# A change to a kernel

A Trainium2 kernel in raw Bass. Each change is traced through the code before it is run; then its result is given, and at the end why.

## The inputs

From the reference program:

~~~python
D_MODEL = 1024
BATCH = 1
SEQ = 256
DEPTH = 2
GRID_W = 64
CTX_LEN = 256
HEAD_DIM = 64
ROPE_BASE = 10000.0
NORM_EPS = 1e-6
GN_EPS = 1e-5
NEG_INF = -1e30
NA_HEADS = D_MODEL // HEAD_DIM // 2
NA_ROWS = 8
NA_COLS = 16
RET_HEADS = D_MODEL // HEAD_DIM // 2
RET_CHUNK = 128
W_A = NA_HEADS * HEAD_DIM
W_B = RET_HEADS * HEAD_DIM
AB_SPLITS = (W_A, 2 * W_A, 3 * W_A, 3 * W_A + W_B, 3 * W_A + 2 * W_B, 3 * W_A + 3 * W_B)
AB_IN = 3 * W_A + 4 * W_B
AB_OUT = W_A + W_B
SWA_Q_HEADS = D_MODEL // HEAD_DIM
SWA_KV_HEADS = 4
SWA_WINDOW = 128
SWA_Q_W = SWA_Q_HEADS * HEAD_DIM
SWA_KV_W = SWA_KV_HEADS * HEAD_DIM
SWA_IN = SWA_Q_W + 2 * SWA_KV_W
SWA_OUT = SWA_Q_W
PEER_HEADS = 8
PEER_KEYS = 128
PEER_EXPERTS = PEER_KEYS * PEER_KEYS
PEER_TOPK = 16
PEER_QDIM = 256
PEER_BLOCK = 128
kernel_name = 'hybrid_na_retention_swa_peer'
_drawn_inputs = setup_inputs
def setup_inputs(seed: int = 0) -> dict:
    key = jax.random.key(seed)
    ks = jax.random.split(key, 24)
    f32 = jnp.float32
    n_even = (DEPTH + 1) // 2
    n_odd = DEPTH // 2
    nrm = lambda k, shape, s: jax.random.normal(k, shape, f32) * s
    base_decay = jnp.log(-jnp.log1p(-jnp.power(2.0, -5.0 - jnp.arange(RET_HEADS, dtype=f32))))
    return {
        'x': nrm(ks[0], (BATCH, SEQ, D_MODEL), 1.0),
        'c': nrm(ks[1], (BATCH, D_MODEL), 1.0),
        'ctx': nrm(ks[2], (BATCH, CTX_LEN, D_MODEL), 1.0),
        'c_ctx': nrm(ks[3], (D_MODEL,), 1.0),
        'mod_w': nrm(ks[4], (DEPTH, D_MODEL, 6 * D_MODEL), D_MODEL ** -0.5),
        'mod_b': nrm(ks[5], (DEPTH, 6 * D_MODEL), 0.02),
        'norm1_g': 1.0 + nrm(ks[6], (DEPTH, D_MODEL), 0.02),
        'norm2_g': 1.0 + nrm(ks[7], (DEPTH, D_MODEL), 0.02),
        'ab_w_in': nrm(ks[8], (n_even, D_MODEL, AB_IN), D_MODEL ** -0.5),
        'ab_w_out': nrm(ks[9], (n_even, AB_OUT, D_MODEL), AB_OUT ** -0.5),
        'na_q_norm': 1.0 + nrm(ks[10], (n_even, HEAD_DIM), 0.02),
        'na_k_norm': 1.0 + nrm(ks[11], (n_even, HEAD_DIM), 0.02),
        'na_rpb': nrm(ks[12], (n_even, NA_HEADS, 2 * NA_ROWS - 1, 2 * NA_COLS - 1), 0.1),
        'ret_log_decay': base_decay[None, None, :] + nrm(ks[13], (n_even, 2, RET_HEADS), 0.05),
        'swa_w_in': nrm(ks[14], (n_odd, D_MODEL, SWA_IN), D_MODEL ** -0.5),
        'swa_w_out': nrm(ks[15], (n_odd, SWA_OUT, D_MODEL), SWA_OUT ** -0.5),
        'swa_q_norm': 1.0 + nrm(ks[16], (n_odd, HEAD_DIM), 0.02),
        'swa_k_norm': 1.0 + nrm(ks[17], (n_odd, HEAD_DIM), 0.02),
        'swa_sink': nrm(ks[18], (n_odd, SWA_Q_HEADS), 0.5),
        'peer_w_q': nrm(ks[19], (DEPTH, D_MODEL, PEER_HEADS * PEER_QDIM), D_MODEL ** -0.5),
        'peer_sub_keys': nrm(ks[20], (DEPTH, PEER_HEADS, 2, PEER_KEYS, PEER_QDIM // 2), (PEER_QDIM // 2) ** -0.5),
        'peer_u': nrm(ks[21], (DEPTH, PEER_EXPERTS, D_MODEL), D_MODEL ** -0.5),
        'peer_v': nrm(ks[22], (DEPTH, PEER_EXPERTS, D_MODEL), 0.5),
    }
def setup_inputs(seed=0):
    import zlib
    import numpy as np
    out = dict(_drawn_inputs(seed))
    spreads = {}
    factors = {'na_q_norm': 5.492,
     'na_k_norm': 4.765,
     'na_rpb': 3.386,
     'swa_q_norm': 8.0,
     'swa_k_norm': 8.0,
     'swa_sink': 8.0}
    for name, (base, spread) in spreads.items():
        noise = np.random.default_rng([zlib.crc32(name.encode()), seed]).standard_normal(out[name].shape)
        drawn = base * np.exp(spread * noise) if base else spread * noise
        out[name] = __import__('jax').numpy.asarray(drawn.astype(out[name].dtype))
    for name, factor in factors.items():
        out[name] = (out[name] * factor).astype(out[name].dtype)
    return out
~~~

## The kernel

This version passes the check below. Parts that the changes do not touch are left out, as marked.

~~~python
from contextlib import ExitStack
import numpy as np
import concourse.bass as bass
from concourse import mybir
ALU = mybir.AluOpType
ACT = mybir.ActivationFunctionType
AX = mybir.AxisListType.X
F32 = mybir.dt.float32
U32 = mybir.dt.uint32
P = 128
D = 1024
KC = D // P
TOK = 256
NT = 2 * TOK // P
HD = 64
GRID_W = 64
NA_ROWS, NA_COLS = 8, 16
WINDOW = 128
NEG = -1e30
LOWEST = -3.4e38
HEADS0 = 8
HEADS1, KV1 = 16, 4
BLK = 512
NW = 3
PH = 8
TOPK = 16
NU = 8
NV = 4
NR = 4
T_ID = 0
T_ROPE = T_ID + P
T_DIST = T_ROPE + 2 * 96
T_MASK = T_DIST + 2 * TOK
T_IOTA = T_MASK + 2 * TOK
T_END = T_IOTA + TOPK
def constant_table():
    t = np.zeros((P, T_END), np.float32)
    t[:, T_ID:T_ID + P] = np.eye(P)
    tok = np.arange(TOK)
    nf = HD // 4
    inv = np.power(10000.0, -np.arange(nf) / nf)
    ang = np.concatenate([(tok // GRID_W)[:, None] * inv, (tok % GRID_W)[:, None] * inv], axis=1)
    rope = np.concatenate([np.cos(ang), -np.sin(ang), np.sin(ang)], axis=1)
    t[:, T_ROPE:T_DIST] = rope.reshape(2, P, 96).transpose(1, 0, 2).reshape(P, 192)
    i, j = np.arange(TOK)[None, :], np.arange(TOK)[:, None]
    t[:, T_DIST:T_MASK] = (i - j).reshape(2, P, TOK).transpose(1, 0, 2).reshape(P, 2 * TOK)
    out = np.abs(i - j) > WINDOW
    t[:, T_MASK:T_IOTA] = np.where(out, NEG, 0.0).reshape(2, P, TOK).transpose(1, 0, 2).reshape(P, 2 * TOK)
    t[:, T_IOTA:] = np.arange(TOPK)
    return t
def bias_places():
    rows = TOK // GRID_W
    kr = min(NA_ROWS, rows)
    t = np.arange(TOK)
    r, c = t // GRID_W, t % GRID_W
    r0 = np.clip(r - kr // 2, 0, rows - kr)
    c0 = np.clip(c - NA_COLS // 2, 0, GRID_W - NA_COLS)
    dr = r[None, :] - r[:, None] + NA_ROWS - 1
    dc = c[None, :] - c[:, None] + NA_COLS - 1
    inside = ((r[None] >= r0[:, None]) & (r[None] < r0[:, None] + kr)
              & (c[None] >= c0[:, None]) & (c[None] < c0[:, None] + NA_COLS))
    return dr, np.where(inside, dc, 2 * NA_COLS - 1)
def spread(costs, first, last):
    total, at, out = sum(costs), 0.0, []
    for c in costs:
        out.append(first + int(at / total * (last - first)))
        at += c
    return out
def backbone(nc, a, out):
    with ExitStack() as ctx:
        def sb(name, shape, dt=F32):
            return ctx.enter_context(nc.sbuf_tensor(name, shape, dt))
        def sem(name):
            return ctx.enter_context(nc.semaphore(name))
        PASS = [(0, [2, 3]), (0, [0, 1]), (1, [0]), (1, [1])]
        NORM = [(0, [2, 3]), (0, [0, 1]), (1, [2, 3]), (1, [0]), (1, [1])]
        KIND0 = ["q", "k", "v", "rq", "rk", "rv", "gate"]
        UNITS, U_OF = [], []
        for l, tl in NORM:
# ... lines 80 to 87 left out
        NORMED, TURNED = ("q", "k", "kv"), ("q", "k", "kv", "rq", "rk")
        normed = [sum(u[3] in NORMED for u in UNITS[:n]) for n in range(len(UNITS) + 1)]
        turned = [sum(u[3] in TURNED for u in UNITS[:n]) for n in range(len(UNITS) + 1)]
        ITEMS, I_OF = [], []
# ... lines 92 to 95 left out
        XN_OF = np.cumsum([0] + [len(tl) for _, tl in NORM]).tolist()
        T_OF = np.cumsum([0] + [len(tl) for _, tl in PASS]).tolist()
        TILE = [(l, t) for l, tl in PASS for t in tl]
        RET = [0, HEADS0, 3 * HEADS0]
        RMS = {k: n for n, k in enumerate([("n1", 0), ("n2", 0), ("n1", 1), ("n2", 1), ("n1", 2), ("n1", 3),
                                           ("n1", 4), ("n2", 2), ("n2", 3)])}
        ROW = {k: n for n, k in enumerate([(p, w) for p in range(4) for w in ("g1", "g2", "A2", "sh2")
                                           if (p, w) != (3, "g2")])}
        VEC = {"g1": 2, "sh2": 3, "A2": 4, "g2": 5}
        X = sb("resid", [P, NT, D])
        W = sb("wring", [P, NW, 2048])
        G2 = sb("g2_rows", [P, 2, D])
        TB = sb("table", [P, T_END])
        VC = sb("vec_cols", [P, P])
        MC = [sb(f"mod_cols{l}", [P, 48, 2]) for l in range(2)]
        SC = sb("silu_c", [P, 2, KC])
        gains = sb("gains", [P, 4, HD])
        LG = sb("log_gamma", [P, 4, 16])
# ... lines 114 to 118 left out
        TOPV = sb("top_vals", [P, 3, 16, TOPK])
        TOPI = sb("top_idx", [P, 3, 16, TOPK], U32)
        spare = sb("spare", [P, 2, P])
        IDX = sb("idx", [P, NR, TOPK], U32)
        BEST = sb("best", [P, NR, TOPK])
        EXPS = sb("exps", [P, NR, TOPK])
        EZ = sb("exp_sum", [P, 3, NR])
        ri = sb("route_idx", [P, 3, TOPK], U32)
        rf = sb("route_idx_f", [P, 4, TOPK])
        rc = sb("route_cand", [P, 2, TOPK * TOPK])
        av_ = sb("act_w", [P, 3, 2, TOPK])
        diag = sb("diag", [P, NV, P])
        TMP = sb("tmp", [P, 512])
        UB = sb("u_rows", [P, NU, D])
        VB = sb("v_rows", [P, NV, D])
        H2 = sb("h2", [P, 3, D])
        AR = sb("arena", [P, 18432])
        PS = ctx.enter_context(nc.psum_tensor("ps", [P, 8, 512], F32))
        ident = TB[:, T_ID:T_ID + P]
        def view(a0, n, pattern, **k):
            return AR[:, a0:a0 + n].rearrange(pattern, **k)
        QA = view(0, 2048, "p (w c n) -> p w c n", w=2, c=4)
        KA = view(2048, 4096, "p (w c n) -> p w c n", w=2, c=4)
        VA = view(6144, 4096, "p (w t n) -> p w t n", w=2, t=NT)
        SK = view(0, 2048, "p (h n) -> p h n", h=16)
# ... lines 144 to 146 left out
        O = view(10240, 2048, "p (t n) -> p t n", t=2)
        XN = O
        HT = view(12288, 2048, "p (k n) -> p k n", k=KC)
        M0 = 14336
        SQ = view(M0, 1024, "p (b n) -> p b n", b=2)
        QN = view(M0 + 1024, 1024, "p (b n) -> p b n", b=2)
        T1, T2 = AR[:, M0 + 2048:M0 + 2560], AR[:, M0 + 2560:M0 + 3072]
        PB = view(M0, 1024, "p (b n) -> p b n", b=2)
        PT = view(M0 + 1024, 1024, "p (b k n) -> p b k n", b=2, k=4)
        NB = view(M0 + 3072, 1024, "p (b t n) -> p b t n", b=2, t=2)
        ST = view(M0, 2048, "p (b w n) -> p b w n", b=2, w=2)
        DC = view(M0 + 2048, 1024, "p (w n) -> p w n", w=2)
        DT = view(M0 + 3072, 1024, "p (w n) -> p w n", w=2)
        OC = view(M0, 1024, "p (t n) -> p t n", t=2)
        G1 = AR[:, M0:M0 + 1024]
        YT = view(M0 + 1024, 1024, "p (b n) -> p b n", b=2)
        ROWS2 = view(M0 + 2048, 2048, "p (w n) -> p w n", w=2)
        MR = AR[0:2, M0 + 2048:M0 + 3072].rearrange("p (b n) -> p b n", b=2)
        QTB = view(M0, 512, "p (b n) -> p b n", b=2)
# ... lines 166 to 182 left out
        pq_mm, pq_ev, ps_mm, tp_done = sem("pq_mm"), sem("pq_ev"), sem("ps_mm"), sem("tp_done")
        routed, exps_done = sem("routed"), sem("exps_done")
        u_in = [sem(f"u_in{i}") for i in range(NU)]
        v_in = [sem(f"v_in{i}") for i in range(NV)]
        u_dot, act_done, w_ready = sem("u_dot"), sem("gelu_done"), sem("w_ready")
        dg_ready, v_used, tile_added, st_out = sem("diag_ready"), sem("v_used"), sem("tile_added"), sem("st_out")
        blocks = []
        def group(kind, l, n, b, split, freed):
            for half in range(2):
                blocks.append(((kind, n, b, half), kind, l, b, split, half, freed[half]))
        for n in range(12):
            group("mod", 0, 0, n, "C", [(mod_mm, 2 * n + 1), (mod_mm, 2 * n + 2)])
        def in_groups(j):
            u0, u1 = U_OF[j]
            for g in dict.fromkeys(UNITS[u][1] for u in range(u0, u1)):
                last = max(u for u in range(u0, u1) if UNITS[u][1] == g)
                group("in", NORM[j][0], j, g, "K", [(pr_half, last + 1), (pr_mm, last + 1)])
        def out_groups(p):
            nt, o0 = len(PASS[p][1]), 2 * T_OF[p]
            for b in range(2):
                group("out", PASS[p][0], p, b, "K", [(op_half, o0 + nt * (b + 1)), (op_mm, o0 + nt * (b + 1))])
            for b in range(4):
                group("wq", PASS[p][0], p, b, "C", [(pq_mm, 16 * p + 4 * b + 2), (pq_mm, 16 * p + 4 * b + 4)])
# ... lines 206 to 216 left out
        def w_wait(eng, key):
            n = place[key]
            eng.wait_ge(w_in[n % NW], 16 * (n // NW + 1))
            return W[:, n % NW, :]
        def c_norm(j):
            return [2.0] + [0.5 * len(NORM[j][1])] * 4
        def c_proj(j):
            u0, u1 = U_OF[j]
            return [7.2] * (u1 - u0) + [0.5] * 2
        def c_attn(p):
            i0, i1 = I_OF[p]
            return [2.9] * (i1 - i0) + [1.0] * 2
        def c_ret(p):
            return [4.0] * (HEADS0 + 1) + [2.0]
        def c_out(p):
            nt = len(PASS[p][1])
            return [1.8] + [0.5] * (2 * nt) + [6.8] * (2 * nt)
        def c_prep(p):
            nt = len(PASS[p][1])
            return [1.8] * 3 + [2.5] + [0.5] * (2 * nt) + [1.95 * nt] * 16 + [0.5]
        def table_of(*parts):
            out = {}
            for costs, first, last in parts:
                for s in spread(costs, first, last):
                    out[s] = out.get(s, 0) + 1
            return out
        S1 = TOPK * 8
        c1 = c_norm(1) + c_proj(1) + c_attn(1) + c_ret(1) + c_out(1) + c_prep(1)
        c3 = c_attn(3) + c_out(3) + c_prep(3)
        WINDOWS = [(0, 4), (4, 6)]
        READY = [3 + 1 + 2 * len(tl) + 5 for _, tl in PASS]
        BESIDE = {0: table_of((c_prep(0)[READY[0]:], 1, 19), (c1, 19, 14 * TOPK + 8),
                              ([3.4] * 24 + [1.0], 2 * S1, 3 * S1), (c_norm(2) + c_proj(2), 3 * S1, 3 * S1 + 24),
                              (c_norm(3) + c_proj(3), 3 * S1 + 26, 4 * S1 - 10)),
                  4: table_of((c_prep(2)[READY[2]:], 4 * S1 + 1, 4 * S1 + 13), (c3, 4 * S1 + 13, 4 * S1 + 6 * TOPK + 8))}
        def chain(*steps):
            for s in steps:
                yield from s
        def ready(p, steps):
            for _ in range(READY[p]):
                next(steps)
            return steps
        def steps_at(T0, slot, steps):
            for _ in range(BESIDE[T0].get(slot, 0)):
                next(steps)
        block = ctx.enter_context(nc.Block())
        @block.sync
        def _(sp):
            sp.dma_start(TB[:, :], a["table"]).then_inc(ld_tab, 16)
            sm = W[:, 2, :]
            sp.dma_start(sm[0:96, 0:P], a["mod_b"].rearrange("l (j p) -> (l j) p", p=P)).then_inc(ld_row, 16)
            sp.dma_start(sm[96:112, 0:P], a["norm1_g"].rearrange("l (j p) -> (l j) p", p=P)).then_inc(ld_row, 16)
            sp.dma_start(sm[112:128, 0:P], a["norm2_g"].rearrange("l (j p) -> (l j) p", p=P)).then_inc(ld_row, 16)
            sp.dma_start(sm[0:8, P:2 * P], a["c"].rearrange("b (j p) -> (b j) p", p=P)).then_inc(ld_row, 16)
            sp.dma_start(sm[8:16, P:2 * P], a["c_ctx"].rearrange("(j p) -> j p", p=P)).then_inc(ld_row, 16)
            src = {"mod": lambda l: a["mod_w"][l], "in": lambda l: (a["ab_w_in"], a["swa_w_in"])[l][0],
                   "out": lambda l: (a["ab_w_out"], a["swa_w_out"])[l][0], "wq": lambda l: a["peer_w_q"][l]}
            for n, (_, kind, l, b, split, half, _) in enumerate(blocks):
                if n == 2:
                    sp.wait_ge(setup_t, 2)
                if n >= NW:
                    sp.wait_ge(*blocks[n - NW][6])
                w = src[kind](l)
                if split == "K":
                    w = w[half * 512:(half + 1) * 512, b * BLK:(b + 1) * BLK]
                else:
                    w = w[:, b * BLK + half * 256:b * BLK + (half + 1) * 256]
                cols = 512 if split == "K" else 256
                sp.dma_start(W[:, n % NW, :].rearrange("p (k n) -> p k n", n=cols),
                             w.rearrange("(k p) n -> p k n", p=P)).then_inc(w_in[n % NW], 16)
            sp.wait_ge(tile_added, len(TILE))
            sp.dma_start(out.rearrange("b (t p) d -> p (b t) d", p=P), X[:, 0:2, :]).then_inc(st_out, 16)
            sp.wait_ge(st_out, 16)
        @block.gpsimd
        def _(pool):
            def gather(table, g, j, ring, nring, landed):
                nc.gpsimd.indirect_dma_start(
                    out=ring[:, j % nring, :], out_offset=None, in_=table,
                    in_offset=bass.IndirectOffsetOnAxis(ap=IDX[:, g % NR, j:j + 1], axis=0))\
                    .then_inc(landed[j % nring], 16)
            for T0, T1_ in WINDOWS:
                l = TILE[T0][0]
                for g in range(8 * T0, 8 * T1_ + 1):
                    if g < 8 * T1_:
                        pool.wait_ge(routed, g + 1)
                    for j in range(TOPK):
                        if g < 8 * T1_:
                            if TOPK * g + j >= NU:
                                pool.wait_ge(u_dot, TOPK * g + j - NU + 1)
                            gather(a[f"peer_u{l}"], g, j, UB, NU, u_in)
                        if g > 8 * T0:
                            if TOPK * (g - 1) + j >= NV:
                                pool.wait_ge(v_used, TOPK * (g - 1) + j - NV + 1)
                            gather(a[f"peer_v{l}"], g - 1, j, VB, NV, v_in)
        @block.tensor
        def _(pe):
            def turn(dst, src, n=P):
                return nc.tensor.transpose(dst, src, ident[0:n, 0:n])
            def ada(l):
                for b in range(12):
                    for half in range(2):
                        w = w_wait(pe, ("mod", l, b, half)).rearrange("p (k n) -> p k n", n=256)
                        for k in range(KC):
                            mm = nc.tensor.matmul(PS[0:2, b % 2, half * 256:(half + 1) * 256], SC[:, :, k], w[:, k, :],
                                                  start=k == 0, stop=k == KC - 1)
                        mm.then_inc(mod_mm, 1)
                        if half == 0 and b >= 1:
                            mod_turn(l, b - 1)
                        yield
                mod_turn(l, 11)
                yield
            def mod_turn(l, b):
                if l == 1 and b == 0:
                    pe.wait_ge(row_ev, ROW[1, "sh2"] + 1)
                pe.wait_ge(mod_row, 12 * l + b + 1)
                for jj in range(4):
                    j = 4 * b + jj
                    mm = turn(PS[:, 5, 2 * j:2 * j + 2], MR[:, b % 2, jj * P:(jj + 1) * P], 2)
                mm.then_inc(mod_tr, 1)
            def row(p, which):
                l, tl = PASS[p]
                c, v, n = tl[0] // 2, VEC[which], ROW[p, which]
                pe.wait_ge(mc_done, l + 1)
                if n:
                    pe.wait_ge(row_ev, n)
                for k in range(KC):
                    mm = nc.tensor.matmul(PS[:, 4 + k // 4, (k % 4) * P:(k % 4 + 1) * P],
                                          MC[l][:, v * KC + k, c:c + 1].broadcast_to([P, P]), ident, start=True, stop=True)
                mm.then_inc(row_mm, 1)
            def norm1(j):
                yield
                tl = NORM[j][1]
                nt = len(tl)
                pe.wait_ge(n1_xn, XN_OF[j + 1])
                pe.wait_ge(*[(mc_done, 1), (tp_done, 16), (tp_done, 32), (pr_ev, turned[U_OF[2][1]]),
                             (pr_ev, turned[U_OF[3][1]])][j])
                for m in range(4):
                    u = 4 * j + m
                    if m >= 2:
                        pe.wait_ge(n1_ev, u - 1)
                    for kk in range(2):
                        for e in range(nt):
                            mm = turn(PS[:, 2 + m % 2, (kk * nt + e) * P:(kk * nt + e + 1) * P],
# ... lines 360 to 362 left out
            def proj(j):
# ... lines 364 to 368 left out
                for u in range(u0, u1 + 2):
# ... lines 370 to 379 left out
                    m = u - 2
                    if m >= u0 and UNITS[m][3] in TURNED:
                        n = turned[m]
                        pe.wait_ge(pr_qn, n + 1)
# ... lines 384 to 491 left out
                    for half in range(2):
                        w = w_wait(pe, ("out", p, b, half)).rearrange("p (k n) -> p k n", n=512)
                        for k in range(4):
                            mm = nc.tensor.matmul(PS[:, u % 2, :], HT[:, 4 * half + k, (t % 2) * P:(t % 2 + 1) * P], w[:, k, :],
                                                  start=half + k == 0, stop=half + k == 4)
                        mm.then_inc((op_half, op_mm)[half], 1)
                    yield
            def prep(p):
                l, tl = PASS[p]
                nt, t0 = len(tl), T_OF[p]
                for which in ("g2", "A2", "sh2"):
                    if (p, which) in ROW:
                        row(p, which)
                    yield
                yield
                pe.wait_ge(op_x, 2 * (t0 + nt))
                for n in range(2 * nt):
                    t, q = t0 + n // 2, n % 2
                    pe.wait_ge(n2_h, t + 1)
                    if n >= 2:
                        pe.wait_ge(n2_ev, 2 * t0 + n - 1)
                    for c in range(4):
                        mm = turn(PS[:, 2 + n % 2, c * P:(c + 1) * P], H2[:, t % 3, (4 * q + c) * P:(4 * q + c + 1) * P])
                    mm.then_inc(n2_tr, 1)
                    yield
                pe.wait_ge(n2_ev, 2 * (t0 + nt))
                pe.wait_ge(sk_in, 16 * min(p + 1, 3))
                lo = (tl[0] % 2) * P
                for hp in range(17):
                    if hp < 16:
                        n = 16 * p + hp
                        w = w_wait(pe, ("wq", p, hp // 4, hp % 4 // 2)).rearrange("p (k n) -> p k n", n=256)
                        if hp >= 2:
                            pe.wait_ge(pq_ev, n - 1)
                        for k in range(KC):
                            mm = nc.tensor.matmul(PS[:, hp % 2, 0:nt * P], w[:, k, (hp % 2) * P:(hp % 2 + 1) * P],
                                                  HT[:, k, lo:lo + nt * P], start=k == 0, stop=k == KC - 1)
                        mm.then_inc(pq_mm, 1)
                    if hp >= 1:
                        m = hp - 1
                        pe.wait_ge(pq_ev, 16 * p + m + 1)
                        if m >= 2:
                            pe.wait_ge(tp_done, 16 * p + m - 1)
                        for e in range(nt):
                            mm = nc.tensor.matmul(PS[:, 2 + m % 2, e * P:(e + 1) * P], QTB[:, m % 2, e * P:(e + 1) * P],
                                                  SK[:, m, :], start=True, stop=True)
                        mm.then_inc(ps_mm, 1)
                    yield
            def gathers(T0, T1_, steps):
                for slot in range(S1 * T0, S1 * T1_ + TOPK):
                    steps_at(T0, slot, steps)
                    s = slot - TOPK
                    if s < S1 * T0:
                        continue
                    if s % S1 == 0 and s:
                        pe.wait_ge(tile_added, s // S1)
                    j = s % TOPK
                    pe.wait_ge(v_in[j % NV], 16 * (s // NV + 1))
                    pe.wait_ge(dg_ready, s + 1)
                    for e in range(2):
                        mm = nc.tensor.matmul(PS[:, 6 + e, :], diag[:, j % NV, :], VB[:, j % NV, e * 512:(e + 1) * 512],
                                              start=s % S1 == 0, stop=s % S1 == S1 - 1, skip_group_check=True)
                    mm.then_inc(v_used, 1)
                assert next(steps, "end") == "end"
            pe.wait_ge(ld_tab, 16)
            pe.wait_ge(ld_row, 80)
            turn(PS[:, 6, 0:P], W[:, 2, 0:P]).then_inc(setup_t, 1)
            turn(PS[:, 7, 0:16], W[0:16, 2, P:2 * P], 16).then_inc(setup_t, 1)
            pe.wait_ge(setup_sc, 1)
            for _ in chain(ada(0), norm1(0), proj(0), attn(0), ret(0), outp(0)):
                pass
            rest = ready(0, prep(0))
            gathers(0, 4, chain(rest, norm1(1), proj(1), attn(1), ret(1), outp(1), prep(1),
                                ada(1), norm1(2), proj(2), norm1(3), proj(3)))
            for _ in chain(norm1(4), proj(4), attn(2), outp(2)):
                pass
            rest = ready(2, prep(2))
            gathers(4, 6, chain(rest, attn(3), outp(3), prep(3)))
        @block.scalar
        def _(act):
            def load_bias(h):
                act.dma_start(NB[:, h % 2, :, :], a["nab"][h].rearrange("(t p) n -> p t n", p=P)).then_inc(nb_in[h % 2], 16)
            def root(which, n, tl):
                act.wait_ge(n_ms, RMS[which, n] + 1)
                lo, hi = tl[0], tl[-1] + 1
                nc.scalar.activation(st[:, 2, lo:hi], st[:, 1, lo:hi], ACT.Sqrt).then_inc(n_rt, 1)
            def ada(l):
                for n in range(25):
                    b = n // 2
                    if n % 2:
                        act.wait_ge(mod_mm, 24 * l + n + 1)
                        if b >= 2:
                            act.wait_ge(mod_tr, 12 * l + b - 1)
                        nc.scalar.activation(MR[:, b % 2, :], PS[0:2, b % 2, :], ACT.Copy).then_inc(mod_row, 1)
                    yield
            def norm1(j):
                l, tl = NORM[j]
                root("n1", j, tl)
                act.wait_ge(n_rs, RMS["n1", j] + 1)
                for t in tl:
                    nc.scalar.activation(XN[:, t % 2, :], X[:, t, :], ACT.Copy, scale=st[:, 3, t:t + 1]).then_inc(n1_xn, 1)
                yield
                for m in range(4):
                    yield
            def proj(j):
                u0, u1 = U_OF[j]
                for u in range(u0, u1 + 2):
                    if u < u1 and UNITS[u][3] in NORMED:
                        n = normed[u]
                        wd = 256 if UNITS[u][3] == "kv" else 512
                        act.wait_ge(pr_mm, u + 1)
                        if n >= 2:
                            act.wait_ge(pr_ms, n - 1)
                        if UNITS[u][0] == 1 and turned[u] >= 2:
                            act.wait_ge(pr_qn, turned[u] - 1)
                        nc.scalar.activation(SQ[:, n % 2, 0:wd], PS[:, (0, 1, 4)[u % 3], 0:wd], ACT.Square).then_inc(pr_sq, 1)
                    m = u - 1
                    if u0 <= m < u1 and UNITS[m][3] in NORMED:
                        n = normed[m]
                        act.wait_ge(pr_ms, n + 1)
                        nc.scalar.activation(nst[:, n % 2, 1, :], nst[:, n % 2, 0, :], ACT.Sqrt).then_inc(pr_rt, 1)
                    m = u - 2
                    if m >= u0 and UNITS[m][3] in TURNED:
                        l, g, t, kind = UNITS[m]
                        n = turned[m]
# ... lines 617 to 626 left out
            def attn(p):
# ... lines 628 to 638 left out
                for i in range(i0, i1 + 2):
                    if i < i1:
# ... lines 641 to 643 left out
                        if i - 2 >= i0:
                            act.wait_ge(at_tr, i - 1)
                        if p == 1 and t == 0 and 1 <= h < HEADS0 - 1:
                            load_bias(h + 1)
                        if l == 1:
# ... lines 649 to 667 left out
                            nc.scalar.activation(DT[:, 1, :], dist, ACT.Exp, scale=LG[:, 1, 8 + h:9 + h],
                                                 bias=LG[:, 2, 8 + h:9 + h]).then_inc(rt_exp, 1)
                    yield
                act.wait_ge(rt_var, p + 1)
                nc.scalar.activation(gst[:, 2, :, :], gst[:, 1, :, :], ACT.Sqrt).then_inc(rt_sd, 1)
                yield
            def outp(p):
                l, tl = PASS[p]
                nt, t0 = len(tl), T_OF[p]
                yield
                for n in range(2 * nt):
                    t, q = tl[n // 2], n % 2
                    act.wait_ge(op_tr, 2 * t0 + n + 1)
                    if n == 0 and p < 3:
                        act.dma_start(SK, a["subk"][l]).then_inc(sk_in, 16)
                    nc.scalar.activation(HT[:, 4 * q:4 * q + 4, (t % 2) * P:(t % 2 + 1) * P],
                                         PS[:, 2 + n % 2, :].rearrange("p (c n) -> p c n", c=4), ACT.Copy).then_inc(op_ev, 1)
                    yield
                for u in range(2 * nt):
                    yield
            def prep(p):
                l, tl = PASS[p]
                nt, t0 = len(tl), T_OF[p]
                for _ in range(3):
                    yield
                root("n2", p, tl)
                yield
                for n in range(2 * nt):
                    t, q = tl[n // 2], n % 2
                    act.wait_ge(n2_tr, 2 * t0 + n + 1)
                    nc.scalar.activation(HT[:, 4 * q:4 * q + 4, (t % 2) * P:(t % 2 + 1) * P],
                                         PS[:, 2 + n % 2, :].rearrange("p (c n) -> p c n", c=4), ACT.Copy).then_inc(n2_ev, 1)
                    yield
                for hp in range(17):
                    if hp < 16:
                        act.wait_ge(pq_mm, 16 * p + hp + 1)
                        if hp >= 2:
                            act.wait_ge(ps_mm, 16 * p + hp - 1)
                        nc.scalar.activation(QTB[:, hp % 2, 0:nt * P], PS[:, hp % 2, 0:nt * P], ACT.Copy).then_inc(pq_ev, 1)
                    yield
            def exps(g):
                act.wait_ge(routed, g + 1)
                if g >= NR:
                    act.wait_ge(w_ready, g - NR + 1)
                nc.scalar.activation(EXPS[:, g % NR, :], BEST[:, g % NR, :], ACT.Exp, bias=EZ[:, 0, g % NR:g % NR + 1],
                                     accum_out=EZ[:, 1, g % NR:g % NR + 1]).then_inc(exps_done, 1)
            def gathers(T0, T1_, steps):
                exps(8 * T0)
                exps(8 * T0 + 1)
                for slot in range(S1 * T0, S1 * T1_ + TOPK):
                    s = slot - TOPK
                    g, j = divmod(s, TOPK)
                    if s >= S1 * T0 and j == 0:
                        act.wait_ge(u_dot, s + TOPK)
                        nc.scalar.activation(av_[:, 1, g % 2, :], av_[:, 0, g % 2, :], ACT.Gelu).then_inc(act_done, 1)
                    steps_at(T0, slot, steps)
                    if s < S1 * T0:
                        continue
                    if j == 0:
                        act.wait_ge(w_ready, g + 1)
                    if s >= NV:
                        act.wait_ge(v_used, s - NV + 1)
                    nc.scalar.activation(diag[:, j % NV, :], ident, ACT.Copy, scale=av_[:, 2, g % 2, j:j + 1]).then_inc(dg_ready, 1)
                    if j == TOPK - 1 and g + 2 < 8 * T1_:
                        exps(g + 2)
                assert next(steps, "end") == "end"
            act.dma_start(X[:, 0:2, :], a["x"].rearrange("b (t p) d -> p (b t) d", p=P)).then_inc(ld_x, 16)
            act.dma_start(X[:, 2:4, :], a["ctx"].rearrange("b (t p) d -> p (b t) d", p=P)).then_inc(ld_x, 16)
            for n, name in enumerate(["na_q_norm", "na_k_norm", "swa_q_norm", "swa_k_norm"]):
                act.dma_start(gains[:, n, :], a[name].broadcast_to([P, HD])).then_inc(ld_g, 16)
            act.dma_start(LG[:, 3, :], a["ret_log_decay"].rearrange("a b c -> a (b c)").broadcast_to([P, 16])).then_inc(ld_g, 16)
            act.dma_start(sink[:, 0, :], a["swa_sink"].broadcast_to([P, HEADS1])).then_inc(ld_g, 16)
            act.wait_ge(setup_t, 2)
            nc.scalar.activation(SC[:, :, :], PS[:, 7, 0:16].rearrange("p (c k) -> p c k", c=2), ACT.Silu).then_inc(setup_sc, 1)
            act.wait_ge(ld_g, 96)
            nc.scalar.activation(LG[:, 0, :], LG[:, 3, :], ACT.Exp).then_inc(lg_e, 1)
            act.wait_ge(ld_x, 32)
            for _ in chain(ada(0), norm1(0), proj(0), attn(0), ret(0), outp(0)):
                pass
            rest = ready(0, prep(0))
            gathers(0, 4, chain(rest, norm1(1), proj(1), attn(1), ret(1), outp(1), prep(1),
                                ada(1), norm1(2), proj(2), norm1(3), proj(3)))
            for _ in chain(norm1(4), proj(4), attn(2), outp(2)):
                pass
            rest = ready(2, prep(2))
            gathers(4, 6, chain(rest, attn(3), outp(3), prep(3)))
        @block.vector
        def _(v):
            count = [0]
            def link(ins):
                count[0] += 1
                ins.then_inc(dv, 1)
                v.wait_ge(dv, count[0])
            def rms(which, n, tl, junk):
                for t in tl:
                    ins = nc.vector.tensor_tensor_reduce(junk(t), X[:, t, :], X[:, t, :], 1.0, 0.0, ALU.mult, ALU.add,
                                                         st[:, 0, t:t + 1])
                link(ins)
                lo, hi = tl[0], tl[-1] + 1
                nc.vector.tensor_scalar(st[:, 1, lo:hi], st[:, 0, lo:hi], 1.0 / D, 1e-6, ALU.mult, ALU.add).then_inc(n_ms, 1)
                v.wait_ge(n_rt, RMS[which, n] + 1)
                nc.vector.reciprocal(st[:, 3, lo:hi], st[:, 2, lo:hi]).then_inc(n_rs, 1)
                v.wait_ge(n_rs, RMS[which, n] + 1)
            def row(dst, p, which):
                n = ROW[p, which]
                v.wait_ge(row_mm, n + 1)
                nc.vector.tensor_copy(dst, PS[:, 4:6, :].rearrange("p b n -> p (b n)")).then_inc(row_ev, 1)
            def mod_cols(l):
                v.wait_ge(mod_tr, 12 * (l + 1))
                link(nc.vector.tensor_tensor(MC[l][:, :, :], PS[:, 5, 0:96].rearrange("p (j c) -> p j c", c=2),
                                             VC[:, 48 * l:48 * l + 48].unsqueeze(2).broadcast_to([P, 48, 2]), ALU.add))
                for at, gn in ((8, 96 + 8 * l), (32, 112 + 8 * l)):
                    ins = nc.vector.scalar_tensor_tensor(
                        out=MC[l][:, at:at + 8, :], in0=MC[l][:, at:at + 8, :], scalar=1.0,
                        in1=VC[:, gn:gn + 8].unsqueeze(2).broadcast_to([P, 8, 2]), op0=ALU.add, op1=ALU.mult)
                ins.then_inc(mc_done, 1)
            def ada(l):
                for _ in range(24):
                    yield
                mod_cols(l)
                yield
# ... lines 789 to 805 left out
            def part_a(u):
                n = normed[u]
                nh = 4 if UNITS[u][3] == "kv" else 8
                v.wait_ge(pr_sq, n + 1)
                if nh < 8:
                    nc.vector.memset(nst[:, n % 2, 2, nh:8], 1.0)
                link(nc.vector.tensor_reduce(nst[:, n % 2, 2, 0:nh], SQ[:, n % 2, 0:nh * HD].rearrange("p (h d) -> p h d", d=HD),
                                             AX, ALU.add))
                nc.vector.tensor_scalar(nst[:, n % 2, 0, :], nst[:, n % 2, 2, :], 1.0 / HD, 1e-6, ALU.mult, ALU.add)\
                  .then_inc(pr_ms, 1)
            def free_psum(u, ins):
                ins.then_inc(pr_free, 1)
                v.wait_ge(pr_free, u + 1)
            def heads(x):
                return x.rearrange("p (h d) -> p h d", d=HD)
            def rotated(src, nh, t):
                r0 = T_ROPE + 96 * t
                cos = TB[:, r0:r0 + 32].unsqueeze(1).unsqueeze(1).broadcast_to([P, nh, 2, 32])
                nsin = TB[:, r0 + 32:r0 + 64].unsqueeze(1).broadcast_to([P, nh, 32])
                sin = TB[:, r0 + 64:r0 + 96].unsqueeze(1).broadcast_to([P, nh, 32])
                s4 = src.rearrange("p (h e d) -> p h e d", e=2, d=32)
                t1 = T1[:, 0:nh * HD].rearrange("p (h e d) -> p h e d", e=2, d=32)
                t2 = T2[:, 0:nh * HD].rearrange("p (h e d) -> p h e d", e=2, d=32)
                nc.vector.tensor_tensor(t1, s4, cos, ALU.mult)
                nc.vector.tensor_tensor(t2[:, :, 0, :], s4[:, :, 1, :], nsin, ALU.mult)
                return nc.vector.tensor_tensor(t2[:, :, 1, :], s4[:, :, 0, :], sin, ALU.mult)
# ... lines 832 to 884 left out
            def proj(j):
                u0, u1 = U_OF[j]
                for u in range(u0, u1 + 2):
                    if u < u1 and UNITS[u][3] in NORMED:
                        part_a(u)
                    if u0 <= u - 1 < u1:
                        part_b(u - 1)
                    yield
# ... lines 893 to 923 left out
            def decay_arg(p, h):
                dist = TB[:, T_DIST:T_DIST + 2 * TOK]
                n = HEADS0 * p + h
                if n >= 1:
                    v.wait_ge(rt_exp, n)
                nc.vector.tensor_scalar(DT[:, 0, :], dist, 0.0, LG[:, 0, h:h + 1], ALU.max, ALU.mult)
                link(nc.vector.tensor_scalar(DT[:, 1, :], dist, 0.0, LG[:, 1, 8 + h:9 + h], ALU.min, ALU.mult))
                nc.vector.tensor_tensor(DT[:, 0, :], DT[:, 0, :], DT[:, 1, :], ALU.add).then_inc(rt_arg, 1)
# ... lines 932 to 988 left out
            def prep(p):
# ... lines 990 to 1001 left out
                if t0 + nt > 3:
                    v.wait_ge(u_dot, S1 * (t0 + nt - 3))
                rms("n2", p, tl, lambda t: H2[:, (t0 + tl.index(t)) % 3, :])
                for e, t in enumerate(tl):
# ... lines 1006 to 1034 left out
            def route(g):
                T, h = divmod(g, 8)
                vals, idx = TOPV[:, T % 3, 2 * h:2 * h + 2, :], TOPI[:, T % 3, 2 * h:2 * h + 2, :]
                best = BEST[:, g % NR, :]
                if g >= 1:
                    v.wait_ge(routed, g)
                if g >= NR:
                    v.wait_ge(exps_done, g - NR + 1)
                    v.wait_ge(v_used, TOPK * (g - NR + 1))
                nc.vector.tensor_copy(rf[:, 0:2, :], idx)
                cand = rc[:, 0, :].rearrange("p (i j) -> p i j", j=TOPK)
                link(nc.vector.tensor_tensor(cand, vals[:, 0, :].unsqueeze(2).broadcast_to([P, TOPK, TOPK]),
                                             vals[:, 1, :].unsqueeze(1).broadcast_to([P, TOPK, TOPK]), ALU.add))
                link(nc.vector.max(best[:, 0:8], rc[:, 0, :]))
                nc.vector.tensor_scalar(EZ[:, 0, g % NR:g % NR + 1], best[:, 0:1], -1.0, None, ALU.mult)
                nc.vector.max_index(ri[:, 0, 0:8], best[:, 0:8], rc[:, 0, :])
                link(nc.vector.match_replace(rc[:, 1, :], best[:, 0:8], rc[:, 0, :], LOWEST))
                link(nc.vector.max(best[:, 8:16], rc[:, 1, :]))
                link(nc.vector.max_index(ri[:, 0, 8:16], best[:, 8:16], rc[:, 1, :]))
                nc.vector.tensor_single_scalar(ri[:, 1, :], ri[:, 0, :], 4, ALU.logical_shift_right)
                link(nc.vector.tensor_single_scalar(ri[:, 2, :], ri[:, 0, :], TOPK - 1, ALU.bitwise_and))
                link(nc.vector.tensor_copy(rf[:, 2:4, :], ri[:, 1:3, :]))
                for p in range(2):
                    oh = rc[:, p, :].rearrange("p (s k) -> p s k", k=TOPK)
                    ins = nc.vector.tensor_tensor(oh, rf[:, 2 + p, :].unsqueeze(2).broadcast_to([P, TOPK, TOPK]),
                                                  TB[:, T_IOTA:T_END].unsqueeze(1).broadcast_to([P, TOPK, TOPK]), ALU.is_equal)
                link(ins)
                for p in range(2):
                    oh = rc[:, p, :].rearrange("p (s k) -> p s k", k=TOPK)
                    ins = nc.vector.tensor_tensor(oh, oh, rf[:, p, :].unsqueeze(1).broadcast_to([P, TOPK, TOPK]), ALU.mult)
                link(ins)
                link(nc.vector.tensor_reduce(rf[:, 2:4, :], rc[:, :, :].rearrange("p b (s k) -> p b s k", k=TOPK), AX, ALU.add))
                nc.vector.scalar_tensor_tensor(out=IDX[:, g % NR, :], in0=rf[:, 2, :], scalar=float(P), in1=rf[:, 3, :],
                                               op0=ALU.mult, op1=ALU.add).then_inc(routed, 1)
            def weigh(g):
                v.wait_ge(exps_done, g + 1)
                link(nc.vector.reciprocal(EZ[:, 2, g % NR:g % NR + 1], EZ[:, 1, g % NR:g % NR + 1]))
                v.wait_ge(act_done, g + 1)
                if g >= 2:
                    v.wait_ge(dg_ready, TOPK * (g - 1))
                nc.vector.scalar_tensor_tensor(out=av_[:, 2, g % 2, :], in0=av_[:, 1, g % 2, :], scalar=EZ[:, 2, g % NR:g % NR + 1],
                                               in1=EXPS[:, g % NR, :], op0=ALU.mult, op1=ALU.mult).then_inc(w_ready, 1)
            def add_tile(T):
                t = TILE[T][1]
                v.wait_ge(v_used, S1 * (T + 1))
                for e in range(2):
                    cols = slice(e * 512, (e + 1) * 512)
                    link(nc.vector.tensor_tensor(TMP[:, :], PS[:, 6 + e, :], G2[:, (0, 0, 1, 1, 0, 0)[T], cols], ALU.mult))
                    ins = nc.vector.tensor_tensor(X[:, t, cols], X[:, t, cols], TMP[:, :], ALU.add)
                    if e == 0:
                        link(ins)
                ins.then_inc(tile_added, 1)
                v.wait_ge(tile_added, T + 1)
            def gathers(T0, T1_, steps):
                route(8 * T0)
                route(8 * T0 + 1)
                for slot in range(S1 * T0, S1 * T1_ + TOPK):
                    steps_at(T0, slot, steps)
                    if slot >= S1 * T1_:
                        continue
                    g, j = divmod(slot, TOPK)
                    v.wait_ge(u_in[j % NU], 16 * (slot // NU + 1))
                    if j == 0 and g >= 2:
                        v.wait_ge(act_done, g - 1)
                    nc.vector.tensor_tensor_reduce(UB[:, j % NU, :], UB[:, j % NU, :], H2[:, g // 8 % 3, :], 1.0, 0.0,
                                                   ALU.mult, ALU.add, av_[:, 0, g % 2, j:j + 1]).then_inc(u_dot, 1)
                    if j == TOPK - 1:
                        weigh(g)
                        if g % 8 == 0 and g > 8 * T0:
                            add_tile(g // 8 - 1)
                        if g + 2 < 8 * T1_:
                            route(g + 2)
                assert next(steps, "end") == "end"
                add_tile(T1_ - 1)
            v.wait_ge(setup_t, 1)
            link(nc.vector.tensor_copy(VC[:, :], PS[:, 6, 0:P]))
            v.wait_ge(lg_e, 1)
            link(nc.vector.tensor_scalar(LG[:, 1, :], LG[:, 0, :], 1.0, None, ALU.mult))
            link(nc.vector.tensor_scalar(LG[:, 2, :], LG[:, 0, :], -float(TOK), None, ALU.mult))
            link(nc.vector.tensor_scalar(LG[:, 0, :], LG[:, 0, :], -1.0, None, ALU.mult))
            nc.vector.tensor_scalar(sink[:, 1, :], sink[:, 0, :], -1.0, None, ALU.mult).then_inc(lg_done, 1)
            v.wait_ge(ld_x, 32)
            v.wait_ge(ld_g, 96)
            n0 = norm1(0)
            next(n0)
            mod_cols(0)
            for _ in chain(n0, proj(0), attn(0), ret(0), outp(0)):
                pass
            rest = ready(0, prep(0))
            gathers(0, 4, chain(rest, norm1(1), proj(1), attn(1), ret(1), outp(1), prep(1),
                                ada(1), norm1(2), proj(2), norm1(3), proj(3)))
            for _ in chain(norm1(4), proj(4), attn(2), outp(2)):
                pass
            rest = ready(2, prep(2))
            gathers(4, 6, chain(rest, attn(3), outp(3), prep(3)))
_INS = ["x", "c", "ctx", "c_ctx", "mod_w", "mod_b", "norm1_g", "norm2_g", "ab_w_in", "ab_w_out", "na_q_norm",
        "na_k_norm", "ret_log_decay", "swa_w_in", "swa_w_out", "swa_q_norm", "swa_k_norm", "swa_sink",
        "peer_w_q"]
def kernel(**inputs):
    import concourse.bacc as _bacc
    from concourse.bass_utils import run_bass_kernel_spmd as _run
    nc = _bacc.Bacc("TRN2", target_bir_lowering=False, num_devices=1)
    laid = {name: np.asarray(inputs[name]) for name in _INS}
    laid["table"] = constant_table()
    rpb = np.asarray(inputs["na_rpb"])[0]
    dr, dc = bias_places()
    padded = np.concatenate([rpb, np.full(rpb.shape[:2] + (1,), NEG, rpb.dtype)], axis=2)
    laid["nab"] = padded[:, dr, dc]
    sk = np.asarray(inputs["peer_sub_keys"])
    laid["subk"] = np.ascontiguousarray(sk.transpose(0, 4, 1, 2, 3)).reshape(2, P, 16, P)
    for l in range(2):
        laid[f"peer_u{l}"] = np.asarray(inputs["peer_u"])[l]
        laid[f"peer_v{l}"] = np.asarray(inputs["peer_v"])[l]
    arrays, aps = {}, {}
    for name, arr in laid.items():
        arr = np.ascontiguousarray(arr)
        arrays[f"in_{name}"] = arr
        aps[name] = nc.dram_tensor(f"in_{name}", arr.shape, mybir.dt.from_np(arr.dtype), kind="ExternalInput").ap()
    out = nc.dram_tensor("out_0", (1, TOK, D), F32, kind="ExternalOutput").ap()
# ... lines 1154 to 1157 left out
~~~

## The check

Each version is built for the chip and then run in the instruction-level simulator with its race detector on. The run must end, and the outputs must be finite and agree with the reference within bounds. A version can fail by a data race, a semaphore race, a deadlock, NaN or inf, wrong values, a read of memory that it has not written, or a refusal by the build. The simulator fills memory that was never written with NaN and refuses most reads of bytes that still belong to an earlier tile.

## Change 1, to the kernel above

~~~diff
--- before.py
+++ after.py
@@ -27,6 +27,7 @@
 NU = 8
 NV = 4
 NR = 4
+LAG = TOPK + 4
 T_ID = 0
 T_ROPE = T_ID + P
 T_DIST = T_ROPE + 2 * 96
@@ -296,18 +297,18 @@
                     .then_inc(landed[j % nring], 16)
             for T0, T1_ in WINDOWS:
                 l = TILE[T0][0]
-                for g in range(8 * T0, 8 * T1_ + 1):
-                    if g < 8 * T1_:
-                        pool.wait_ge(routed, g + 1)
-                    for j in range(TOPK):
-                        if g < 8 * T1_:
-                            if TOPK * g + j >= NU:
-                                pool.wait_ge(u_dot, TOPK * g + j - NU + 1)
-                            gather(a[f"peer_u{l}"], g, j, UB, NU, u_in)
-                        if g > 8 * T0:
-                            if TOPK * (g - 1) + j >= NV:
-                                pool.wait_ge(v_used, TOPK * (g - 1) + j - NV + 1)
-                            gather(a[f"peer_v{l}"], g - 1, j, VB, NV, v_in)
+                for slot in range(S1 * T0, S1 * T1_ + LAG):
+                    if slot < S1 * T1_:
+                        if slot % TOPK == 0:
+                            pool.wait_ge(routed, slot // TOPK + 1)
+                        if slot >= NU:
+                            pool.wait_ge(u_dot, slot - NU + 1)
+                        gather(a[f"peer_u{l}"], slot // TOPK, slot % TOPK, UB, NU, u_in)
+                    s = slot - LAG
+                    if s >= S1 * T0:
+                        if s >= NV:
+                            pool.wait_ge(v_used, s - NV + 1)
+                        gather(a[f"peer_v{l}"], s // TOPK, s % TOPK, VB, NV, v_in)
         @block.tensor
         def _(pe):
             def turn(dst, src, n=P):
@@ -538,9 +539,9 @@
                         mm.then_inc(ps_mm, 1)
                     yield
             def gathers(T0, T1_, steps):
-                for slot in range(S1 * T0, S1 * T1_ + TOPK):
+                for slot in range(S1 * T0, S1 * T1_ + LAG):
                     steps_at(T0, slot, steps)
-                    s = slot - TOPK
+                    s = slot - LAG
                     if s < S1 * T0:
                         continue
                     if s % S1 == 0 and s:
@@ -714,12 +715,13 @@
             def gathers(T0, T1_, steps):
                 exps(8 * T0)
                 exps(8 * T0 + 1)
-                for slot in range(S1 * T0, S1 * T1_ + TOPK):
-                    s = slot - TOPK
+                for slot in range(S1 * T0, S1 * T1_ + LAG):
+                    s = slot - LAG
+                    if slot % TOPK == 0 and S1 * T0 < slot <= S1 * T1_:
+                        g = slot // TOPK - 1
+                        act.wait_ge(u_dot, slot)
+                        nc.scalar.activation(av_[:, 1, g % 2, :], av_[:, 0, g % 2, :], ACT.Gelu).then_inc(act_done, 1)
                     g, j = divmod(s, TOPK)
-                    if s >= S1 * T0 and j == 0:
-                        act.wait_ge(u_dot, s + TOPK)
-                        nc.scalar.activation(av_[:, 1, g % 2, :], av_[:, 0, g % 2, :], ACT.Gelu).then_inc(act_done, 1)
                     steps_at(T0, slot, steps)
                     if s < S1 * T0:
                         continue
@@ -1088,8 +1090,12 @@
             def gathers(T0, T1_, steps):
                 route(8 * T0)
                 route(8 * T0 + 1)
-                for slot in range(S1 * T0, S1 * T1_ + TOPK):
+                for slot in range(S1 * T0, S1 * T1_ + LAG):
                     steps_at(T0, slot, steps)
+                    if slot % TOPK == 1 and slot > S1 * T0 + TOPK:
+                        weigh(slot // TOPK - 1)
+                    if slot % S1 == LAG and slot - S1 >= S1 * T0 and slot < S1 * T1_:
+                        add_tile(slot // S1 - 1)
                     if slot >= S1 * T1_:
                         continue
                     g, j = divmod(slot, TOPK)
@@ -1099,9 +1105,6 @@
                     nc.vector.tensor_tensor_reduce(UB[:, j % NU, :], UB[:, j % NU, :], H2[:, g // 8 % 3, :], 1.0, 0.0,
                                                    ALU.mult, ALU.add, av_[:, 0, g % 2, j:j + 1]).then_inc(u_dot, 1)
                     if j == TOPK - 1:
-                        weigh(g)
-                        if g % 8 == 0 and g > 8 * T0:
-                            add_tile(g // 8 - 1)
                         if g + 2 < 8 * T1_:
                             route(g + 2)
                 assert next(steps, "end") == "end"
~~~

### Trace

1. Hunks in order.
- `LAG = TOPK + 4` is a new constant, 20.
- Pool: one slot loop. The u gather runs at `slot`, the v gather at `s = slot - LAG`. Touches IDX, UB, VB, `routed`, `u_dot`, `v_used`, `u_in`, `v_in`.
- PE: the v matmul moves from 16 to 20 slots behind (banks 6 and 7, `diag`, VB, `tile_added`, `v_used`).
- ACT: the Gelu has its own condition on `slot`; diag copies lag by 20; `exps(g + 2)` follows them (`act_done`, `dg_ready`, `w_ready`, `exps_done`).
- DVE: the loop end moves; `weigh` runs at `slot % TOPK == 1`, `add_tile` at `slot % S1 == LAG`.
- DVE: the old calls of both are removed at `j == TOPK - 1`.

2. Coverage, with S1 = 128. Window (0, 4): `weigh` fires when `slot > 16` and `slot % 16 == 1`. Slot 17 gives `weigh(0)`, slot 33 gives `weigh(1)`, slot 513 gives `weigh(31)`. The loop ends at 531 and the call stands before the `continue`. Window (4, 6): slot 529 gives 33 - 1 = 32, and slot 769 gives 47. Every group is weighed once.

3. Gelu: `S1 * T0 < slot <= S1 * T1_`. Slot 16 gives g = 0 with `act.wait_ge(u_dot, 16)`; slot 512 gives g = 31. In window (4, 6), slot 528 gives 32 and slot 768 gives 47. The name `g` is reassigned by `divmod(s, TOPK)` before the diag code uses it.

4. `add_tile`: in window (0, 4), slots 148, 276 and 404 give T = 0, 1, 2, and the call after the loop gives 3. In window (4, 6), slot 532 fails since 404 < 512; slot 660 gives 5 - 1 = 4; the end gives 5. PE waits `tile_added, s // S1` at s = 128, that is slot 148, after its own steps there. DVE needs `v_used` 128, whose last matmul is s = 127 at slot 147. No cycle closes.

5. Can Pool block that matmul? Its v gather s = 127 follows the u gather of slot 147, which waits `u_dot` 140. DVE stands at slot 148 with 148 dots issued. In general a v gather s waits `v_used` s - 3, from PE slot s + 16, four slots earlier. Progress follows slot order.

6. Does `weigh(g)` at slot 16g + 17 stall? It waits `act_done` g + 1 from the Gelu at ACT slot 16g + 16. Before it ACT has issued the diag for s = 16g - 5, which waits `v_used` 16g - 8, a matmul at PE slot 16g + 11. It also waits `dg_ready` 16(g - 1), whose last diag is at ACT slot 16g + 3. `exps(g)` runs at ACT slot 16g + 3 for later groups, or at the window's start. All lie earlier. ACT's first diag of g, slot 16g + 20, waits `w_ready` g + 1, three slots after the weigh.

7. Removing `weigh` from the group's end removes its waits on `exps_done`, `act_done` g + 1 and `dg_ready`. Does the next group's dot overwrite unread values? Group g writes `av_[:, 0, g % 2]`; the reader of that half is the Gelu of g - 2, held by `v.wait_ge(act_done, g - 1)`. For g = 2 this waits 1, the Gelu of group 0. Closed.

8. Moving the Gelu earlier relative to the diags: it writes `av_[:, 1, g % 2]`, last read by `weigh(g - 2)`. At ACT slot 16(g + 1) the diags have reached s = 16g - 5, so ACT has passed `w_ready` g at slot 16g + 4. For g = 2 the Gelu is at slot 48, and `w_ready` 2 was waited at slot 36. That covers `weigh(0)`. At g = 32 the earlier window's weighs were all awaited.

9. `weigh(g)` writes `av_[:, 2, g % 2]`. The diags of g - 2 read that half, and `dg_ready` 16(g - 1) counts all of them. The scalar operand from `reciprocal` is behind `link`, which matters because the Trainium skill, under VectorE, says a same-engine scalar read can be stale without a semaphore.

10. Is the IDX ring of four deep enough for the longer lag? The v gathers of g occupy slots 16g + 20 to 16g + 35. `route(g + 4)` runs at the end of DVE slot 16g + 47 and waits `v_used` 16(g + 1). A used VB row means its gather has landed, so the index was read. The u gathers of g ended before their dots. BEST and EZ row 0 are guarded by `exps_done` g + 1 in terms of the old group, and `exps(g + 4)` waits `w_ready` g + 1 before EXPS and EZ row 1 change. Those counts suffice.

11. VB, UB and DMA counts. The v gather waits `v_used` s - 3, so the matmul at s - 4 has finished with that row, and its `v_in` value was already awaited. DMA completion may be out of order between the two gathers, but each ring slot has its own semaphore, as the Trainium skill's DMA text requires for buffers in flight. PE waits `16 * (s // NV + 1)` and DVE `16 * (slot // NU + 1)`, both matching. The last window-0 s is 511, the first of the next is 512.

12. PSUM banks 6 and 7: DVE reads them after `v_used` S1(T + 1); PE's `start=s % S1 == 0` matmul waits for `tile_added`. Within `add_tile`, both banks are read before `ins.then_inc(tile_added, 1)`.

13. Does the later `add_tile` reach a reader of X too late? `norm1(2)` starts at slot 384 and uses tiles 2 and 3, T = 0 and 1, added by slot 276. `norm1(3)` starts at 3 * 128 + 26 = 410 and uses tile 0, T = 2, added at slot 404 with a wait on `tile_added`. Six slots remain. Tile 1 is added at the window's end, before `norm1(4)`. The output DMA waits `tile_added` 6.

14. H2 ring: `prep` waits on `u_dot`, whose slots do not move. G2 row 0 is rewritten by pass 2 only after window (0, 4); G2 row 1 is written by slot 232 and first read at 404. TMP: no printed line shows a value kept in it over a yield.

15. Side work still runs at the same slot on PE, ACT and DVE, before that slot's matmul, diag or weigh; the Gelu alone precedes it and needs only dots of earlier slots. The last BESIDE slot is 502 or 616, within the loops, so the `"end"` asserts hold. No new tile or operand form appears.

16. Weighing: nothing found breaks order, count or coverage. The riskiest access is `norm1(3)` reading `X[:, 0, :]` soon after the delayed `add_tile(2)`, closed by slot 404 preceding 410 and `v.wait_ge(tile_added, T + 1)`. The second is the earlier Gelu, closed by `act.wait_ge(w_ready, g + 1)` at the previous group's first diag. The forecast is a pass, with a small remainder for the unseen steps.

Verdict before the run: it passes the check (chance of passing: 91 in 100).

### Result

The version deadlocked.

~~~text
DeadlockException: Deadlock detected!
simulate(): machine quiescent with 8 timeline(s) still parked — deadlock:
  Core 0: ACT waits for DVE, DVE waits for ACT.
  Core 0: ACT is stuck at I-14901 (Activation, kernel.py:578): n_ms (Sem118) is 6 and must be >= 7. DVE I-19496 (TensorScalarPtr, kernel.py:769) would add 1, but comes 9 instructions after I-19480, where DVE is stuck; 2 more instructions would add to it.
  Core 0: DVE is stuck at I-19480 (Reciprocal, kernel.py:1073): exps_done (Sem166) is 32 and must be >= 33. ACT I-15018 (Activation, kernel.py:713) would add 1, but comes 79 instructions after I-14901, where ACT is stuck; 15 more instructions would add to it.
  Core 0: PL is stuck at I-4454 (EventSemaphore, just before kernel.py:294): routed (Sem165) is 32 and must be >= 33. DVE I-19881 (TensorScalarPtr, kernel.py:1069) would add 1, but comes 227 instructions after I-19480, where DVE is stuck; 15 more instructions would add to it.
  Core 0: PE is stuck at I-11002 (EventSemaphore, just before kernel.py:315): n1_xn (Sem121) is 7 and must be >= 8. ACT I-14903 (Activation, kernel.py:593) would add 1, but comes 1 instruction after I-14901, where ACT is stuck.
  Core 0: SP is stuck at I-279 (DMACopy, kernel.py:286): pr_half (Sem124) is 33 and must be >= 34. PE I-11021 (Matmult, kernel.py:378) would add 1, but comes 14 instructions after I-11002, where PE is stuck; 2 more instructions would add to it.
~~~

## Trying a fix

DVE is stuck in `weigh` at `Reciprocal`: `exps_done` is 32, needed 33, so the call is `weigh(32)`. ACT is past window (0, 4), in `root` of `norm1(4)`, where `n_ms` is 6 and must be 7. DVE adds that only after its loop; `exps(32)` comes later on ACT, in `gathers(4, 6)`. Pool, PE and SP wait behind them. The new line `slot % TOPK == 1 and slot > S1 * T0 + TOPK` has no upper bound. With `LAG` 20 the loop runs to slot 531, so slot 529 passes and gives 529 // 16 - 1 = 32. Window (4, 6) repeats it at slot 785 with group 48, which does not exist. A repair must stop after slot `S1 * T1_ + 1`, as the Gelu's guard stops at `S1 * T1_`. Bounding the condition leaves the lag and all other guards intact.

~~~diff
--- before.py
+++ after.py
@@ -1093,5 +1093,5 @@
                 for slot in range(S1 * T0, S1 * T1_ + LAG):
                     steps_at(T0, slot, steps)
-                    if slot % TOPK == 1 and slot > S1 * T0 + TOPK:
+                    if slot % TOPK == 1 and S1 * T0 + TOPK < slot < S1 * T1_ + TOPK:
                         weigh(slot // TOPK - 1)
                     if slot % S1 == LAG and slot - S1 >= S1 * T0 and slot < S1 * T1_:
~~~

The bound 528 keeps slot 513 for group 31 and drops 529; in the second window 784 keeps 769 for group 47 and drops 785. Each window then weighs 32 and 16 groups once, and group 32 is still weighed at slot 529 of the second window. No wait or count is added. The remaining risk is a second fault that the deadlock hid, in the second window or around `add_tile`; the recounted ring guards show none. Chance of passing: 92 in 100.

The patched version passed the check.

The run confirms the bound on `weigh`: the patched version passes, though it was not run on a chip. The patch cures the fault: it removes the surplus call in each window, adds no wait and keeps the lag, the earlier Gelu and the later `add_tile`. It gives up no part of the change. The guards of Gelu and `add_tile` have upper bounds already, so no other printed place needs mending.

## Why change 1 failed

The deciding rule comes from the code: each engine meets its waits in its own instruction order, so a wait can never be met if the engine that would raise the count must first pass a wait that only later instructions of the waiting engine can meet. Here `exps(32)` stands behind ACT's wait for `n_ms` 7 in `norm1(4)`, and DVE's increment for that stands after the loop that holds `weigh(32)`. Before the change, `weigh(g)` stood at `j == TOPK - 1`, below the `continue` for `slot >= S1 * T1_`, so a drain slot could not reach it. A chip would hang too.

The trace in hindsight. Step 2 went wrong: "Slot 17 gives `weigh(0)`, slot 33 gives `weigh(1)`, slot 513 gives `weigh(31)`. The loop ends at 531". It took 513 as the last match and concluded "Every group is weighed once", without testing 513 + 16 = 529, which is below the loop end it had just written down. It even listed 529 as the first match of window (4, 6), giving 32, without noticing that the first window also contains that slot. Window (4, 6) has the same slip: its loop runs through 787, so 785 matches.

Step 6 tested the waits of `weigh(g)` only for groups whose `exps(g)` comes in the same window. Its "All lie earlier" is false for the `weigh(32)` at slot 529 of window (0, 4), since `exps(32)` comes at the start of ACT's next window. The conditions for Gelu and `add_tile` carry upper bounds, and the one for `weigh` visibly has none.

Step 15 is slightly off: `spread` returns values strictly below `last`, so the side steps end at or before 501 and 615. Its conclusion about the asserts is unaffected. Step 16's "nothing found breaks order, count or coverage" falls with step 2.

To carry over. When a modulo condition can match in the tail of a software-pipelined loop, because the tail grew or because the call moved there, list every matching slot up to the loop end. Check that each call is meant for that window, and that no other engine must wait for something after this loop before it reaches the increment that the call needs.
